# A change to a kernel

A Trainium2 kernel in raw Bass. Each change is traced through the code before it is run; then its result is given, and at the end why.

## The inputs

From the reference program:

~~~python
D_MODEL = 2048
BATCH = 1
SEQ = 256
DEPTH = 2
GRID_W = 64
CTX_LEN = 256
HEAD_DIM = 128
A_Q_HEADS = 8
A_KV_HEADS = 2
B_Q_HEADS = 8
B_KV_HEADS = 2
WINDOW = 128
ATTN_BLOCK = 128
ROPE_THETA = 10000.0
AXIS_DIM = HEAD_DIM // 2
Q_WIDTH = (A_Q_HEADS + B_Q_HEADS) * HEAD_DIM
KV_WIDTH = (A_KV_HEADS + B_KV_HEADS) * HEAD_DIM
ATTN_IN_WIDTH = Q_WIDTH + 2 * KV_WIDTH
HYENA_ORDER = 2
HYENA_IN_WIDTH = (HYENA_ORDER + 1) * D_MODEL
SHORT_CONV = 3
FILTER_EMB = 33
FILTER_HIDDEN = 64
DECAY_TARGET = 1e-2
FAST_DECAY_PCT = 0.3
SLOW_DECAY_PCT = 1.5
MAX_DECAY = math.log(DECAY_TARGET) / FAST_DECAY_PCT
MIN_DECAY = math.log(DECAY_TARGET) / SLOW_DECAY_PCT
D_FF = 4 * D_MODEL
N_MOD = 6
N_ATTN_LAYERS = (DEPTH + 1) // 2
N_HYENA_LAYERS = DEPTH // 2
EPS = 1e-6
kernel_name = 'hybrid_swa_axial_hyena_dit_block'
_drawn_inputs = setup_inputs
def setup_inputs(seed: int = 0) -> dict:
    key = jax.random.key(seed)
    ks = iter(jax.random.split(key, 40))
    def nrm(shape, scale):
        return scale * jax.random.normal(next(ks), shape, jnp.float32)
    D = D_MODEL
    NA = N_ATTN_LAYERS
    NH = N_HYENA_LAYERS
    return {
        'x': nrm((BATCH, SEQ, D), 1.0),
        'c': nrm((BATCH, D), 1.0),
        'ctx': nrm((BATCH, CTX_LEN, D), 1.0),
        'c_ctx': nrm((D,), 1.0),
        'mod_w': nrm((DEPTH, D, N_MOD * D), 0.5 * D ** -0.5),
        'mod_b': nrm((DEPTH, N_MOD * D), 0.01),
        'norm_mix_g': 1.0 + nrm((DEPTH, D), 0.02),
        'norm_mlp_g': 1.0 + nrm((DEPTH, D), 0.02),
        'attn_w_in': nrm((NA, D, ATTN_IN_WIDTH), D ** -0.5),
        'attn_w_out': nrm((NA, Q_WIDTH, D), Q_WIDTH ** -0.5),
        'attn_sink': nrm((NA, A_Q_HEADS), 1.0),
        'attn_q_norm': 1.0 + nrm((NA, HEAD_DIM), 0.02),
        'attn_k_norm': 1.0 + nrm((NA, HEAD_DIM), 0.02),
        'hy_w_in': nrm((NH, D, HYENA_IN_WIDTH), D ** -0.5),
        'hy_b_in': nrm((NH, HYENA_IN_WIDTH), 0.01),
        'hy_conv_w': nrm((NH, SHORT_CONV, HYENA_IN_WIDTH), SHORT_CONV ** -0.5),
        'hy_conv_b': nrm((NH, HYENA_IN_WIDTH), 0.01),
        'hy_f_w1': nrm((NH, FILTER_EMB, FILTER_HIDDEN), FILTER_EMB ** -0.5),
        'hy_f_b1': nrm((NH, FILTER_HIDDEN), 0.1),
        'hy_f_freq1': 1.0 + nrm((NH, FILTER_HIDDEN), 0.02),
        'hy_f_w2': nrm((NH, FILTER_HIDDEN, FILTER_HIDDEN), FILTER_HIDDEN ** -0.5),
        'hy_f_b2': nrm((NH, FILTER_HIDDEN), 0.1),
        'hy_f_freq2': 1.0 + nrm((NH, FILTER_HIDDEN), 0.02),
        'hy_f_w3': nrm((NH, FILTER_HIDDEN, HYENA_ORDER * D), FILTER_HIDDEN ** -0.5),
        'hy_skip': nrm((NH, HYENA_ORDER, D), 0.5),
        'hy_w_out': nrm((NH, D, D), D ** -0.5),
        'hy_b_out': nrm((NH, D), 0.01),
        'mlp_w1': nrm((DEPTH, D, D_FF), D ** -0.5),
        'mlp_w2': nrm((DEPTH, D_FF, D), D_FF ** -0.5),
        'final_g': 1.0 + nrm((D,), 0.02),
    }
def setup_inputs(seed=0):
    import zlib
    import numpy as np
    out = dict(_drawn_inputs(seed))
    spreads = {}
    factors = {'norm_mix_g': 2.884,
     'norm_mlp_g': 4.523,
     'attn_sink': 64.0,
     'attn_q_norm': 8.0,
     'attn_k_norm': 8.0,
     'hy_b_in': 12.164,
     'hy_conv_b': 12.977,
     'hy_f_freq1': 4.704,
     'hy_f_freq2': 5.087,
     'hy_b_out': 200.0,
     'final_g': 24.79}
    for name, (base, spread) in spreads.items():
        noise = np.random.default_rng([zlib.crc32(name.encode()), seed]).standard_normal(out[name].shape)
        drawn = base * np.exp(spread * noise) if base else spread * noise
        out[name] = jnp.asarray(drawn.astype(out[name].dtype))
    for name, factor in factors.items():
        out[name] = (out[name] * factor).astype(out[name].dtype)
    return out
~~~

## The kernel

This version passes the check below. Parts that the changes do not touch are left out, as marked.

~~~python
import math
from contextlib import ExitStack
import numpy as np
import concourse.bass as bass
from concourse import mybir
P = 128
D = 2048
TOK = 256
KB = D // P
D_FF = 4 * D
GRID_W = 64
HEAD = 128
THETA = 10000.0
WINDOW = 128
EPS = 1e-6
QSCALE = HEAD ** -0.5
HEADS = 16
A_HEADS = 8
KV_HEADS = 4
KV_COL = HEADS * HEAD
# ... lines 21 to 26 left out
N_MOD = 6
UNIT_KB = 4
UNIT_COLS = 256
SLAB = 1024
RING = 4
# ... lines 32 to 39 left out
ds = bass.ds
# ... lines 41 to 48 left out
IDENT, SWAP, N_CONST = 0, P, 2 * P
# ... lines 50 to 53 left out
    ident = np.eye(P, dtype=f32)
    swap = np.zeros((P, P), f32)
# ... lines 56 to 87 left out
def build(nc, a):
    stack = ExitStack()
    def sem(name):
        return stack.enter_context(nc.semaphore(name))
    def sb(name, shape, dt=F32, scope=None):
        return (scope or stack).enter_context(nc.sbuf_tensor(name, shape, dt))
    with stack:
# ... lines 95 to 97 left out
        mod = sb("mod", [P, 2 * N_MOD * KB])
# ... lines 99 to 103 left out
        ones = sb("ones", [P, P])
        neg_sink = sb("neg_sink", [P, HEADS])
# ... lines 106 to 109 left out
        rs_k, rs_q = sb("rs_k", [P, 8]), sb("rs_q", [P, 2 * HEADS])
        rs_filter = sb("rs_filter", [P, 32])
        raw = sb("raw", [P, RING, UNIT_KB, UNIT_COLS])
        w_hi = sb("w_hi", [P, RING, UNIT_KB, UNIT_COLS], F32R)
        w_lo = sb("w_lo", [P, RING, UNIT_KB, UNIT_COLS], F32R)
        slab = sb("slab", [P, RING, SLAB])
# ... lines 116 to 121 stand in the diff
            hid_2 = sb("hid_2", [HID, TOK], scope=s)
            f_w = sb("f_w", [HID, 2 * HID + 4], scope=s)
            feats = sb("feats", [FILTER_EMB, TOK], scope=s)
            w3 = sb("w3", [HID, 2, 2, 512], scope=s)
            decay = sb("decay", [P, 2, 2, 512], scope=s)
            taps = sb("taps", [P, 2, 2, 512], scope=s)
            spec = sb("spec", [P, 4, 512], scope=s)
            acc_odd = sb("acc_odd", [P, 2, SLAB], scope=s)
            rows = sb("rows", [2, SLAB], scope=s)
            sum_sq = sb("sum_sq", [P, 4, 2 * TOK], scope=s)
            fwd0 = sb("fwd0", [P, 2, 2 * NFREQ], scope=s)
        with ExitStack() as mid:
# ... lines 134 to 143 stand in the diff
        with ExitStack() as s:
            hm = sb("hm", [P, 2, 4, TOK], scope=s)
            sq = sb("sq", [P, 2, 4, TOK], scope=s)
            rn = [sb(n, [P, 2 * TOK], scope=s) for n in ("rn_a", "rn_r", "rn_y")]
            rn.append(rn[1])
            xc = sb("xc", [P, KB, TOK], scope=s)
            rs_tok = sb("rs_tok", [P, 2 * TOK], scope=s)
        with ExitStack() as s:
# ... lines 152 to 158 stand in the diff
            h_spec = sb("h_spec", [P, 4, 512], scope=s)
            y_spec = sb("y_spec", [P, 2, 4, 256], scope=s)
            fwd = sb("fwd", [P, 2, 2 * NFREQ], scope=s)
            back = sb("back", [P, 4, TOK], scope=s)
        ps = stack.enter_context(nc.psum_tensor("ps", [P, 8, 512], F32))
        ps_all = ps[:].rearrange("p b n -> p (b n)")
        spec_dram = nc.dram_tensor("spec_dram", (8, P, 4, 512), F32, kind="Internal").ap()
        ident = const[:, IDENT:IDENT + P]
        swap = const[:, SWAP:SWAP + P]
        cos, sin = rope[:, COS:COS + TOK], rope[:, SIN:SIN + TOK]
        mask = rope[:, MASK:N_ROPE].rearrange("p (h b k) -> p h b k", h=KV_HEADS, b=2)
        def vec(name, i=0, n=1):
            return vecs[:, ds(VECS[name] + i, n)]
        in_const, in_vecs, in_x, in_ctx = sem("in_const"), sem("in_vecs"), sem("in_x"), sem("in_ctx")
        in_fw, in_feats, in_fwd0 = sem("in_fw"), sem("in_feats"), sem("in_fwd0")
        in_rope = sem("in_rope")
# ... lines 175 to 177 left out
        unit_landed = [sem(f"unit_landed{j}") for j in range(RING)]
        slab_landed = [sem(f"slab_landed{j}") for j in range(RING)]
        hi_ready, split_ready = sem("hi_ready"), sem("split_ready")
        units_done = sem("units_done")
        lo_copied, psum_free = sem("lo_copied"), sem("psum_free")
# ... lines 183 to 191 left out
        rs_v, rs_root = sem("rs_v"), sem("rs_root")
        gains, normed, norm_hi, norm_ready = sem("gains"), sem("normed"), sem("norm_hi"), sem("norm_ready")
        x_hi_added = sem("x_hi_added")
        squared, hidden_hi, hidden_ready = sem("squared"), sem("hidden_hi"), sem("hidden_ready")
        centred, tapped = sem("centred"), sem("tapped")
# ... lines 197 to 203 stand in the diff
        scores, scored_v, row_max, exp_done, prob_v, probs_turned, probs_copied = (sem(n) for n in (
            "scores", "scored_v", "row_max", "exp_done", "prob_v", "probs_turned", "probs_copied"))
        scored_w, recip_v, v_copied = sem("scored_w"), sem("recip_v"), sem("v_copied")
        b_scaled = sem("b_scaled")
        head_out, head_hi, head_ready = sem("head_out"), sem("head_hi"), sem("head_ready")
        h_landed = sem("h_landed")
        turned, tok_ready, z_spec, spec_v, y_back = (sem(n) for n in (
            "turned", "tok_ready", "z_spec", "spec_v", "y_back"))
# ... lines 212 to 218 stand in the diff
        M_Q = 0
        M_KV, M_ATT = M_Q + 4, M_Q + 12
        M_OUT = M_ATT + 8
        M_MLP0 = M_OUT + 4
# ... lines 223 to 225 left out
        FIN_Q, FIN_KV, FIN_ATT, FIN_OUT, FIN_MLP0 = 1, 2, 3, 4, 5
        FIN_HY = FIN_MLP0 + 8
        FIN_HOUT = FIN_HY + 4
        half = SLAB // P
        class Slabs:
            def __init__(self, layer, halves, per, m4, first_kb=0):
                self.layer, self.halves, self.per, self.m4, self.kb0 = layer, halves, per, m4, first_kb
            def each(self, i, j0, n):
                nh = len(self.halves)
                for j in range(j0, j0 + n):
                    kb = self.kb0 + i * (self.per // nh) + j // nh
                    first = isinstance(kb, int) and kb == 0
                    yield j % RING, self.m4 + i * (self.per // RING) + j // RING, kb, j % nh, self.halves[j % nh], first
        def sp_slabs(e, sl, i, j0, n):
            for slot, m4, kb, _, h, _ in sl.each(i, j0, n):
                e.wait_ge(slabs_used, 4 * m4 + slot + 1)
                e.dma_start(slab[:, slot, :], a["mod_w"][sl.layer, ds(kb * P, P), ds(h * SLAB, SLAB)]
                            ).then_inc(slab_landed[slot], 16)
        def sp_iter(e, T, w, row, col, i, sl):
            for n in range(8):
                e.wait_ge(split_ready, 8 * T + n - 3)
                src = w[ds(row + (n % 4) * UNIT_KB * P, UNIT_KB * P), ds(col + (n // 4) * UNIT_COLS, UNIT_COLS)]
                e.dma_start(raw[:, n % RING], src.rearrange("(k p) n -> p k n", p=P)
                            ).then_inc(unit_landed[n % RING], 16)
# ... lines 250 to 255 stand in the diff
        def sp_call(e, T, n, w, row, col, sl):
            with e.Fori(0, n) as i:
                sp_iter(e, T + i, w, row, col + i * 512, i, sl)
        def pe_iter(e, T, tile, ready, ctx_tile=None, stats=None, before=None):
            for n in range(8):
# ... lines 261 to 265 left out
                e.wait_ge(hi_ready, 8 * T + n + 1)
                if ready:
                    e.wait_ge(*ready(n % 4))
                if n % 4 == 0:
                    e.wait_ge(psum_free, 2 * T + g - 1)
                for kk in range(UNIT_KB):
                    kb = (n % 4) * UNIT_KB + kk
# ... lines 273 to 277 left out
                e.wait_ge(split_ready, 8 * T + n + 1)
                for kk in range(UNIT_KB):
                    kb = (n % 4) * UNIT_KB + kk
                    for fb in range(2):
                        for t, bank in ((tile, 2 * g + fb), (ctx_tile, 4 + 2 * g + fb)):
                            if t is not None:
# ... lines 284 to 300 stand in the diff
            e.wait_ge(unit_landed[n % RING], 16 * (2 * T + n // 4 - 1))
            e.wait_ge(units_done, 8 * T + n - 3)
            e.activation(w_hi[:, n % RING], raw[:, n % RING], ACT.Copy).then_inc(hi_ready, 1)
        def dve_split(e, T, n):
            e.wait_ge(hi_ready, 8 * T + n + 1)
            e.tensor_tensor(w_lo[:, n % RING], raw[:, n % RING], w_hi[:, n % RING].bitcast(F32),
                            ALU.subtract).then_inc(split_ready, 1)
        def dve_slabs(e, sl, i, j0, n):
            for slot, m4, kb, ac, _, first in sl.each(i, j0, n):
                e.wait_ge(slab_landed[slot], 16 * (m4 + 1))
                scale = silu[:, ds(kb, 1)]
                if first:
                    e.tensor_scalar(acc[:, ac], slab[:, slot], scale, None, ALU.mult).then_inc(slabs_used, 1)
                else:
# ... lines 315 to 324 stand in the diff
        class Readout:
            def bank(self, g, part):
                return ps[:, 2 * g:2 * g + 2, part * TOK:(part + 1) * TOK]
            def act_wait(self, e, T, g):
                e.wait_ge(units_done, 8 * T + 4 * g + 4)
                e.wait_ge(psum_free, 2 * T + g - 1)
            def act_head(self, e, T, g):
                self.act_wait(e, T, g)
                e.activation(lo_sum[:, g], self.bank(g, 1), ACT.Copy).then_inc(lo_copied, 1)
# ... lines 334 to 337 left out
        class Queries(Readout):
            def __init__(self, i):
                self.i = i
            def act_head(self, e, T, g):
                self.act_wait(e, T, g)
                e.activation(lo_sum[:, g], self.bank(g, 1), ACT.Copy, scale=QSCALE).then_inc(lo_copied, 1)
            def dve_head(self, e, T, g):
# ... lines 345 to 353 stand in the diff
                self.act_wait(e, T, g)
                e.activation(lo_sum[:, g], self.bank(g, 1), ACT.Copy)
# ... lines 356 to 365 stand in the diff
                self.ready = {G1: FIN_KV, G2: FIN_MLP0, G3: FIN_HY - 1, G4: FIN_HOUT}[gate] + 2
            def act_head(self, e, T, g):
                self.act_wait(e, T, g)
                e.wait_ge(mod_ready, self.ready)
                for fb in range(2):
                    f = 4 * self.i + 2 * g + fb
                    bias = gate_bias[:, ds(f, 1)] if self.bias else 0.0
                    ins = e.activation(lo_sum[:, g, fb], ps[:, 2 * g + fb, TOK:2 * TOK], ACT.Identity,
                                       bias=bias, scale=mod[:, ds(self.gate + f, 1)])
                ins.then_inc(lo_copied, 1)
            def dve_head(self, e, T, g):
                e.wait_ge(lo_copied, 2 * T + g + 1)
                for fb in range(2):
                    f = 4 * self.i + 2 * g + fb
                    xf = x[:, ds(f, 1), :]
                    ins = e.scalar_tensor_tensor(xf, ps[:, 2 * g + fb:2 * g + fb + 1, 0:TOK],
                                                 mod[:, ds(self.gate + f, 1)], xf, ALU.mult, ALU.add)
                ins.then_inc(x_hi_added, 1)
                e.wait_ge(x_hi_added, self.n_out + 2 * self.i + g + 1)
                xg = x[:, ds(4 * self.i + 2 * g, 2), :]
                e.tensor_tensor(xg, xg, lo_sum[:, g], ALU.add).then_inc(psum_free, 1)
        class Hidden(Readout):
            def __init__(self, i, n_hid):
                self.i, self.n = i, n_hid
            def dve_head(self, e, T, g):
                e.wait_ge(lo_copied, 2 * T + g + 1)
                e.tensor_tensor(sum_sb[:, g], self.bank(g, 0), lo_sum[:, g], ALU.add).then_inc(psum_free, 1)
                e.wait_ge(psum_free, 2 * T + g + 1)
                e.scalar_tensor_tensor(sum_sb[:, g], sum_sb[:, g], 0.0, sum_sb[:, g],
                                       ALU.max, ALU.mult).then_inc(squared, 1)
            def act_tail(self, e, T, g):
                e.wait_ge(squared, self.n + 2 * self.i + g + 1)
                e.activation(alt[:, ds(4 * self.i + 2 * g, 2), 0:TOK], sum_sb[:, g], ACT.Copy).then_inc(hidden_hi, 1)
# ... lines 399 to 404 left out
            def __init__(self, part, col, n):
                self.part, self.col, self.n = part, col, n
            def act_head(self, e, T, g):
                self.act_wait(e, T, g)
                for fb in range(2):
                    ins = e.activation(lo_sum[:, g, fb], ps[:, 2 * g + fb, TOK:2 * TOK], ACT.Identity,
                                       bias=vec("b_in", self.col + 2 * g + fb))
                ins.then_inc(lo_copied, 1)
            def dve_head(self, e, T, g):
                e.wait_ge(lo_copied, 2 * T + g + 1)
                e.tensor_tensor(sum_sb[:, g], self.bank(g, 0), lo_sum[:, g], ALU.add).then_inc(psum_free, 1)
# ... lines 416 to 433 left out
        def act_iter(e, T, prev, cur, norm=None, ctx_chunk=None, stats=None, after_unit=None):
            for n in range(8):
                act_split(e, T, n)
                if norm and n < 4:
                    act_norm_hi(e, norm[0], norm[4], n)
                if ctx_chunk is not None and n == 5:
                    act_norm_hi(e, 1, alt, ctx_chunk)
                if stats is not None and n == 5:
                    act_stats(e, *stats, T - 1)
                if after_unit:
                    after_unit(n)
                if n == 0 and prev:
                    prev.act_tail(e, T - 1, 0)
                if n == 3 and prev:
                    prev.act_head(e, T - 1, 1)
                if n == 4 and prev:
                    prev.act_tail(e, T - 1, 1)
                if n == 7:
                    cur.act_head(e, T, 0)
        def act_flush(e, T, r):
            r.act_tail(e, T, 0)
            r.act_head(e, T, 1)
            r.act_tail(e, T, 1)
        def dve_iter(e, T, prev, cur, i, sl, finish=None, norm=None, ctx_chunk=None, after_unit=None):
            for n in range(8):
                if norm and n < 4:
                    dve_normalise(e, *norm[:4], n)
                if ctx_chunk is not None and n == 5:
                    dve_normalise(e, *NORM_CTX[:4], ctx_chunk)
                dve_split(e, T, n)
                if norm and n < 4:
                    dve_norm_lo(e, norm[0], norm[4], n)
                if ctx_chunk is not None and n == 5:
                    dve_norm_lo(e, 1, alt, ctx_chunk)
                if after_unit:
                    after_unit(n)
                if n == 0 and prev:
                    prev.dve_tail(e, T - 1, 0)
                if n == 3:
                    if finish:
                        dve_finish(e, *finish)
                    if prev:
                        prev.dve_head(e, T - 1, 1)
                if n == 4 and prev:
                    prev.dve_tail(e, T - 1, 1)
                if n >= 4 and sl:
                    r = sl.per // 4
                    dve_slabs(e, sl, i, (n - 4) * r, r)
                if n == 7:
                    cur.dve_head(e, T, 0)
        def dve_flush(e, T, r):
            r.dve_tail(e, T, 0)
            r.dve_head(e, T, 1)
            r.dve_tail(e, T, 1)
        def act_call(e, T, n, prev, kind, norm=None, k=None):
# ... lines 489 to 494 left out
        def dve_call(e, T, n, prev, kind, sl, finish=None, norm=None):
# ... lines 496 to 517 left out
        def dve_rsqrt(e, r, sums, n, scale, eps, out, *waits, temps=(rs_a, rs_r, rs_y, rs_t)):
            for w in waits:
                e.wait_ge(*w)
            A, R, Y, Tm = (t[:, 0:n] for t in temps)
            e.tensor_scalar(A, sums, scale, eps, ALU.mult, ALU.add).then_inc(rs_v, 1)
            e.wait_ge(rs_v, 6 * r + 1)
            e.reciprocal(R, A).then_inc(rs_v, 1)
            e.wait_ge(rs_root, r + 1)
            e.tensor_tensor(Tm, Y, Y, ALU.mult).then_inc(rs_v, 1)
            e.wait_ge(rs_v, 6 * r + 3)
            e.tensor_tensor(Tm, Tm, A, ALU.mult).then_inc(rs_v, 1)
            e.wait_ge(rs_v, 6 * r + 4)
            e.tensor_scalar(Tm, Tm, -0.5, 1.5, ALU.mult, ALU.add).then_inc(rs_v, 1)
            e.wait_ge(rs_v, 6 * r + 5)
            e.tensor_tensor(out, Y, Tm, ALU.mult).then_inc(rs_v, 1)
            e.wait_ge(rs_v, 6 * r + 6)
        def act_root(e, r, n, temps=(rs_a, rs_r, rs_y, rs_t)):
            e.wait_ge(rs_v, 6 * r + 2)
            e.activation(temps[2][:, 0:n], temps[1][:, 0:n], ACT.Sqrt).then_inc(rs_root, 1)
# ... lines 537 to 585 left out
        SL_KV = Slabs(0, [5, 6], 16, M_KV)
# ... lines 587 to 595 left out
        def mod_col(layer, half_):
            return layer * N_MOD * KB + half_ * HB
# ... lines 598 to 602 left out
        def _(e):
# ... lines 604 to 609 left out
            with e.Fori(0, 2) as cc:
                for par in range(2):
                    c = 2 * cc + par
                    for j in range(16):
# ... lines 614 to 622 left out
                        if j in (4, 7):
                            name, dst, signal = (("x", x, in_x), ("ctx", xc, in_ctx))[j // 7]
                            e.dma_start(dst[:, ds(4 * c, 4), :], a[name][:, ds(4 * c, 4), :]).then_inc(signal, 16)
            for j in range(START_RING):
                e.wait_ge(start_free[j], 4 * 2 + 1)
# ... lines 628 to 635 stand in the diff
            sp_call(e, T_OUT, 4, a["attn_w_out"], 0, 0, SL_OUT)
            def mlp(layer, T, q_, sl_up, sl_down):
                sp_call(e, T, 4, a[f"mlp_w1_{layer}"], 0, q_ * D, sl_up)
                sp_call(e, T + 4, 4, a[f"mlp_w2_{layer}"], q_ * D, 0, sl_down)
            mlp(0, T_MLP0, 0, SL_UP0, sl_mlp0(0, 1))
            with e.Fori(1, w_ff) as q_:
# ... lines 642 to 663 left out
        def _(e):
            e.sem_inc(units_done, 8)
            e.sem_inc(taps_mm, 4)
            e.sem_inc(mod_cols, 1)
# ... lines 668 to 685 left out
            with e.Fori(0, 2) as cc:
                for par in range(2):
                    c = 2 * cc + par
                    for o in range(2):
# ... lines 690 to 695 left out
                        for tb in range(2):
                            mm = e.matmul(ps[:, tb, :], hid_2[:, tb * P:(tb + 1) * P], w3[:, par, o, :],
                                          start=True, stop=True)
                        mm.then_inc(taps_mm, 1)
# ... lines 700 to 708 left out
                        for f in range(4):
                            e.wait_ge(spec_copied, 4 * (2 * c + o) + f + 1)
                            for kb in range(2):
                                mm = e.matmul(ps[:, 2 + f % 2, :], fwd0[:, kb, f * P:(f + 1) * P], taps[:, o, kb, :],
                                              start=(kb == 0), stop=(kb == 1))
                            mm.then_inc(spec_mm, 1)
# ... lines 715 to 718 left out
                    for w in range(2):
                        for b in range(half):
# ... lines 721 to 723 left out
                            mm = e.matmul(out, rows[:, b * P:(b + 1) * P], ident[0:2, w:w + 1],
                                          start=False, stop=True)
                    mm.then_inc(start_turned, 1)
            e.wait_ge(sq_summed, 10)
            for c in range(4):
                mm = e.matmul(ps[:, 1, :], ones[:], sum_sq[:, c, :], start=(c == 0), stop=(c == 3))
            mm.then_inc(square_sums, 8)
            e.wait_ge(start_summed, 5)
            with e.Fori(0, 4) as i:
# ... lines 733 to 777 stand in the diff
                    e.wait_ge(q_v, 3 * pair)
                e.matmul(ps[:, 0, :], swap, q[:, ds(2 * pair, 2), :], start=True, stop=True).then_inc(q_swapped, 1)
            def pe_step(kv, i, last=False):
                n = 8 * kv + i
                if i < 8:
                    if i % 4 == 0:
                        e.wait_ge(q_v, 3 * (2 * kv + i // 4) + 3)
                    if after(n, 2):
                        e.wait_ge(exp_done, n - 1)
                    e.matmul(ps[:, 1 + i % 2, :], q_rot[:, i // 4, i // 2 % 2, (i % 2) * P:(i % 2 + 1) * P],
                             kt[:, ds(kv, 1), :], start=True, stop=True).then_inc(scores, 1)
# ... lines 789 to 792 left out
                if after(n, 3) and i < 11:
# ... lines 794 to 796 left out
                    for kc in range(4):
                        mm = e.transpose(ps[:, 3 + (i + 1) % 2, kc * P:(kc + 1) * P],
                                         probs[:, (i - 3) % 4, kc * P:(kc + 1) * P], ident)
                    mm.then_inc(probs_turned, 1)
                if after(n, 5) and i % 2 == 1:
                    head = 4 * kv + (i - 5) // 2
                    if i == 5:
                        e.wait_ge(v_copied, kv + 1)
                    e.wait_ge(probs_copied, n - 3)
                    e.wait_ge(head_ready, head + 1)
                    at = (i - 5) // 2 % 2
                    for kc in range(4):
                        mm = e.matmul(ps[:, 5 + at, 0:TOK], v_now[:, kc, :], probs_t[:, at, kc, :],
# ... lines 810 to 903 left out
        def _(e):
            e.sem_inc(hi_ready, 8)
            e.sem_inc(lo_copied, 2)
            e.sem_inc(spec_copied, 2)
            e.wait_ge(in_vecs, 16)
            e.activation(silu_e[:], vec("c", 0, 2 * KB), ACT.Exp, scale=-1.0).then_inc(silu_exp, 1)
# ... lines 910 to 913 left out
            with e.Fori(0, 4) as c:
                for o in range(2):
                    e.wait_ge(spec_stored, 16 * (2 * c + o + 1))
                    for f in range(4):
                        e.wait_ge(spec_mm, 4 * (2 * c + o) + f + 1)
                        e.activation(spec[:, f], ps[:, 2 + f % 2, :], ACT.Copy).then_inc(spec_copied, 1)
# ... lines 920 to 927 left out
                    if o == 0:
                        e.wait_ge(sq_summed, 2 * c + 2)
                        for k, (src, landed) in enumerate(((x, in_x), (xc, in_ctx))):
                            e.wait_ge(landed, 16 * (c + 1))
                            e.activation(sq[:, k], src[:, ds(4 * c, 4), :], ACT.Square).then_inc(squares, 1)
                e.activation(rows[:].rearrange("w (b n) -> w b n", b=2), ps[0:2, 4:6, :], ACT.Copy).then_inc(rows_copied, 1)
            act_root(e, 0, 2 * TOK, rn)
# ... lines 935 to 956 stand in the diff
                    e.wait_ge(probs_turned, n - 2)
                    head = 4 * kv + (i - 3) // 2
                    if i % 2 == 1 and after(head, 2):
                        e.wait_ge(head_out, head - 1)
                    q_at = (i + 1) % 2
                    e.activation(probs_t[:, (i - 3) // 2 % 2, :, q_at * P:(q_at + 1) * P],
                                 ps[:, 3 + q_at, :].rearrange("p (k t) -> p k t", k=4), ACT.Copy).then_inc(probs_copied, 1)
                if after(n, 6) and i % 2 == 0:
                    head, at = 4 * kv + (i - 6) // 2, (i - 6) // 2 % 2
                    e.wait_ge(head_out, head + 1)
                    e.activation(alt[:, ds(head, 1), 0:TOK], ps[:, 5 + at:6 + at, 0:TOK], ACT.Copy).then_inc(head_hi, 1)
                if i < 8:
# ... lines 969 to 972 left out
                    e.activation(probs[:, i % 4, :], ps[:, 1 + i % 2, :], ACT.Exp, bias=m[:, 0:1],
                                 scale=rs_q[:, ds(n, 1)], accum_out=m[:, 1:2])
                    e.activation(m[:, 2:3], vec("sink", 4 * kv + i // 2), ACT.Exp, bias=m[:, 0:1]).then_inc(exp_done, 1)
                if after(n, 1) and i < 9:
                    e.wait_ge(recip_v, n)
                    p_ = probs[:, (i - 1) % 4, :]
                    e.activation(p_, p_, ACT.Identity, scale=sm[:, (i - 1) % 2, 3:4]).then_inc(prob_v, 1)
# ... lines 980 to 986 stand in the diff
                h0, n_out = 32 * layer + 8 * q_, (OUT_M0, OUT_M1)[layer] + 8 * q_
                norm = NORM_MLP[layer] if prev is None else None
                r = act_call(e, T, 4, prev, lambda i: Hidden(i, h0), norm)
# ... lines 990 to 1006 left out
            def hyena(c, norm=None):
                prev = None
                def copy_turned(o, hf):
                    e.wait_ge(turned, 2 * (2 * c + o) + hf + 1)
                    e.activation(z_tok[:, hf].rearrange("p a n -> p (a n)"), ps[:, 4 - 2 * o + hf, :],
                                 ACT.Copy).then_inc(tok_ready, 1)
# ... lines 1013 to 1042 left out
        def _(e):
# ... lines 1044 to 1082 left out
            with e.Fori(0, 2) as cc:
                for par in range(2):
# ... lines 1085 to 1112 left out
                    for w, dst in enumerate((mod, mod_ctx)):
                        ins = e.tensor_tensor(dst[:, ds(half * c, half)], ps[:, 4, w * half:(w + 1) * half],
                                              vec("mod_b", half * c, half), ALU.add)
                    ins.then_inc(start_summed, 1)
            e.wait_ge(start_summed, 5)
            e.sem_inc(mod_ready, 1)
            dve_rsqrt(e, 0, ps[:, 1, :], 2 * TOK, 1.0 / D, EPS, rs_tok[:], (square_sums, 8), temps=rn)
            dve_rsqrt(e, 1, tap_sums[:], 32, 1.0, EPS, rs_filter[:], (rows_copied, 4))
            e.wait_ge(mod_ready, 2)
            dve_gain(e, 1, gain[:, 0:KB], mods(0, 1), vec("mix_g", 0, KB))
# ... lines 1123 to 1138 stand in the diff
                e.tensor_tensor(q_sin[:], ps[:, bank, :].rearrange("p (a t) -> p a t", a=2), sin_b, ALU.mult)
                e.tensor_tensor(dst, src, tb_, ALU.mult).then_inc(done, 1)
# ... lines 1141 to 1163 stand in the diff
                cos_b = cos.rearrange("p (a t) -> p a t", a=1).to_broadcast([P, 2, TOK])
                e.tensor_tensor(q_sin[:], ps[:, 0, :].rearrange("p (a t) -> p a t", a=2), sin_b, ALU.mult).then_inc(q_v, 1)
                e.tensor_tensor(q_rot[:, at], hq, cos_b, ALU.mult).then_inc(q_v, 1)
                e.wait_ge(q_v, 3 * pair + 2)
                e.tensor_tensor(q_rot[:, at], q_rot[:, at], q_sin[:], ALU.add).then_inc(q_v, 1)
                e.wait_ge(q_v, 3 * pair + 3)
            def dve_step(kv, i, last=False):
                n = 8 * kv + i
                if i < 8:
# ... lines 1173 to 1176 left out
                    part = s_[:, (1 - i % 2) * P:(2 - i % 2) * P]
                    e.tensor_tensor(part, part, mask[:, ds(kv, 1), i % 2, :], ALU.add).then_inc(scored_v, 1)
# ... lines 1179 to 1195 left out
                if after(n, 6) and i % 2 == 0:
                    head, at = 4 * kv + (i - 6) // 2, (i - 6) // 2 % 2
# ... lines 1198 to 1338 left out
~~~

## The check

Each version is built for the chip and then run in the instruction-level simulator with its race detector on. The run must end, and the outputs must be finite and agree with the reference within bounds. A version can fail by a data race, a semaphore race, a deadlock, NaN or inf, wrong values, a read of memory that it has not written, or a refusal by the build. The simulator fills memory that was never written with NaN and refuses most reads of bytes that still belong to an earlier tile.

## Change 1, to the kernel above

~~~diff
--- before.py
+++ after.py
@@ -116,6 +116,8 @@
         acc = sb("acc", [P, 2, SLAB])
         lo_sum = sb("lo_sum", [P, 2, 2, TOK])
         sum_sb = sb("sum_sb", [P, 2, 2, TOK])
+        k_sq = sum_sb[:].rearrange("p a b t -> p (a b) t")
+        q_sin = lo_sum[:, 0]
         with ExitStack() as early:
             s = early
             hid_a, hid_k, hid_1 = (sb(n, [HID, TOK], scope=s) for n in ("hid_a", "hid_k", "hid_1"))
@@ -134,10 +136,7 @@
             s = mid
             probs = sb("probs", [P, 4, 512], scope=s)
             probs_t = sb("probs_t", [P, 2, 4, TOK], scope=s)
-            k_sq = probs_t[:, 0]
             q_rot = sb("q_rot", [P, 2, 2, TOK], scope=s)
-            q_sin = sb("q_sin", [P, 2, TOK], scope=s)
-            v = sb("v", [P, KV_HEADS, 4, HEAD], scope=s)
             v_now = sb("v_now", [P, 4, HEAD], scope=s)
         lat = sb("lat", [P, KB, 2 * TOK], F32R)
         alt = sb("alt", [P, KB, 2 * TOK], F32R)
@@ -152,7 +151,7 @@
             rope = sb("rope", [P, N_ROPE], scope=s)
             q = sb("q", [P, HEADS, TOK], scope=s)
             kt = sb("kt", [P, KV_HEADS, 2 * TOK], scope=s)
-            vt = sb("vt", [P, KV_HEADS, 2 * TOK], scope=s)
+            v = sb("v", [P, 4, KV_HEADS * HEAD], scope=s)
         with ExitStack() as s:
             u = sb("u", [P, 3, 4, TOK], scope=s)
             z_tok = sb("z_tok", [P, 2, 2, 256], scope=s)
@@ -197,7 +196,7 @@
         hid_mm, hid_v, hid_sin = sem("hid_mm"), sem("hid_v"), sem("hid_sin")
         taps_mm, taps_ready = sem("taps_mm"), sem("taps_ready")
         spec_mm, spec_copied, spec_stored = sem("spec_mm"), sem("spec_copied"), sem("spec_stored")
-        vt_turned, v_ready = sem("vt_turned"), sem("v_ready")
+        v_ready = sem("v_ready")
         k_swapped, k_v, k_squared, kq_sums, k_spread = (sem(n) for n in (
             "k_swapped", "k_v", "k_squared", "kq_sums", "k_spread"))
         q_swapped, q_v = sem("q_swapped"), sem("q_v")
@@ -212,7 +211,7 @@
         conv_v = [sem("conv_v0"), sem("conv_v1")]
         z_hi, z_ready = sem("z_hi"), sem("z_ready")
         stored = [sem(f"stored{c}") for c in range(4)]
-        T_Q, T_KV, T_OUT, T_MLP0 = 1, 5, 7, 11
+        T_Q, T_K, T_V, T_OUT, T_MLP0 = 1, 5, 6, 7, 11
         T_HY = T_MLP0 + 32
         T_HOUT = T_HY + 12
         T_MLP1 = T_HOUT + 4
@@ -250,6 +249,16 @@
                 if sl and n >= 4:
                     r = sl.per // 4
                     sp_slabs(e, sl, i, (n - 4) * r, r)
+        def value_unit(buf, n):
+            return buf[:, n % RING].rearrange("p (k a) n -> p k (a n)", k=2)
+        def sp_values(e, T, w, col, sl):
+            for n in range(8):
+                e.wait_ge(split_ready, 8 * T + n - 3)
+                src = w[2 * n * P:2 * (n + 1) * P, col:col + 4 * HEAD]
+                e.dma_start(value_unit(raw, n), src.rearrange("(k p) n -> p k n", p=P)
+                            ).then_inc(unit_landed[n % RING], 16)
+                if n >= 4:
+                    sp_slabs(e, sl, 1, (n - 4) * 4, 4)
         def start_slot(j):
             j %= START_RING
             return slab[:, j] if j < RING else raw[:, j - RING].rearrange("p k n -> p (k n)")
@@ -284,17 +293,38 @@
                                 mm = e.matmul(ps[:, bank, 0:TOK], w_lo[:, n % RING, kk, fb * P:(fb + 1) * P],
                                               t[:, kb, 0:TOK], start=False, stop=(kb == KB - 1))
                 mm.then_inc(units_done, 1)
+        V_BANKS = (4, 5, 0, 1)
+        def pe_values(e, T, after_unit):
+            for n in range(8):
+                hi, lo = value_unit(w_hi, n), value_unit(w_lo, n)
+                e.wait_ge(hi_ready, 8 * T + n + 1)
+                if n == 0:
+                    e.wait_ge(psum_free, 2 * T_K + 1)
+                for kk in range(2):
+                    kb = 2 * n + kk
+                    for part in range(2):
+                        for tb, bank in enumerate(V_BANKS):
+                            act = (lat, alt)[tb // 2][:, kb, ds(part * TOK + tb % 2 * P, P)]
+                            e.matmul(ps[:, bank, :], act, hi[:, kk, :], start=(kb == 0 and part == 0), stop=False)
+                e.wait_ge(split_ready, 8 * T + n + 1)
+                for kk in range(2):
+                    kb = 2 * n + kk
+                    for tb, bank in enumerate(V_BANKS):
+                        act = (lat, alt)[tb // 2][:, kb, ds(tb % 2 * P, P)]
+                        mm = e.matmul(ps[:, bank, :], act, lo[:, kk, :], start=False, stop=(kb == KB - 1))
+                mm.then_inc(units_done, 1)
+                after_unit(n)
         def pe_call(e, T, n, tile, ready, k=None):
             pe_iter(e, T, tile, ready(0))
             with e.Fori(1, n) as i:
                 pe_iter(e, T + i, tile, ready(i), None, None if k is None else (k, i - 1))
-        def pe_finish(e, sl_count, fin, n_acc):
+        def pe_finish(e, sl_count, fin, n_acc, bank=4):
             e.wait_ge(slabs_used, 4 * sl_count + 4)
             e.wait_ge(mod_ready, fin + 1)
             for h in range(n_acc):
                 for b in range(half):
                     at = h * half + b
-                    mm = e.matmul(ps[:, 4, at:at + 1], acc[:, h, b * P:(b + 1) * P], ones[:, 0:1],
+                    mm = e.matmul(ps[:, bank, at:at + 1], acc[:, h, b * P:(b + 1) * P], ones[:, 0:1],
                                   start=True, stop=True)
             mm.then_inc(mod_cols, 1)
         def act_split(e, T, n):
@@ -315,10 +345,10 @@
                     e.wait_ge(slabs_used, 4 * m4 + slot + 5 - len(sl.halves))
                     e.scalar_tensor_tensor(acc[:, ac], slab[:, slot], scale, acc[:, ac],
                                            ALU.mult, ALU.add).then_inc(slabs_used, 1)
-        def dve_finish(e, fin, dests):
+        def dve_finish(e, fin, dests, bank=4):
             e.wait_ge(mod_cols, fin + 1)
             for h, at in enumerate(dests):
-                ins = e.tensor_tensor(mod[:, ds(at, half)], ps[:, 4, h * half:(h + 1) * half], vec("mod_b", at, half),
+                ins = e.tensor_tensor(mod[:, ds(at, half)], ps[:, bank, h * half:(h + 1) * half], vec("mod_b", at, half),
                                       ALU.add)
             ins.then_inc(mod_ready, 1)
             e.wait_ge(mod_ready, fin + 2)
@@ -345,9 +375,7 @@
                 e.wait_ge(lo_copied, 2 * T + g + 1)
                 e.scalar_tensor_tensor(q[:, ds(4 * self.i + 2 * g, 2), :], self.bank(g, 0), QSCALE, lo_sum[:, g],
                                        ALU.mult, ALU.add).then_inc(psum_free, 1)
-        class KeysValues(Readout):
-            def __init__(self, dst):
-                self.dst = dst
+        class Keys(Readout):
             def ctx_bank(self, g, part):
                 return ps[:, 4 + 2 * g:6 + 2 * g, part * TOK:(part + 1) * TOK]
             def act_head(self, e, T, g):
@@ -356,10 +384,21 @@
                 e.activation(sum_sb[:, g], self.ctx_bank(g, 1), ACT.Copy).then_inc(lo_copied, 1)
             def dve_head(self, e, T, g):
                 e.wait_ge(lo_copied, 2 * T + g + 1)
-                d = self.dst[:, 2 * g:2 * g + 2, :]
+                d = kt[:, 2 * g:2 * g + 2, :]
                 e.tensor_tensor(d[:, :, 0:TOK], self.bank(g, 0), lo_sum[:, g], ALU.add)
                 e.tensor_tensor(d[:, :, TOK:2 * TOK], self.ctx_bank(g, 0), sum_sb[:, g],
                                 ALU.add).then_inc(psum_free, 1)
+        class Values(Readout):
+            def act_head(self, e, T, g):
+                if g == 1:
+                    e.wait_ge(units_done, 8 * T + 8)
+                    for tb, bank in enumerate(V_BANKS):
+                        e.activation(v[:, tb], ps[:, bank, :], ACT.Copy).then_inc(v_ready, 1)
+                    e.sem_inc(lo_copied, 2)
+            def dve_head(self, e, T, g):
+                if g == 1:
+                    e.wait_ge(v_ready, 4)
+                    e.sem_inc(psum_free, 2)
         class Gated(Readout):
             def __init__(self, gate, i, n_out, bias=None):
                 self.gate, self.i, self.n_out, self.bias = gate, i, n_out, bias
@@ -628,8 +667,9 @@
             sp_call(e, T_Q, 4, a["attn_w_in"], 0, 0, SL_Q)
             e.wait_ge(norm_ready, 8)
             e.dma_start(rope[:], a["rope"]).then_inc(in_rope, 16)
-            sp_call(e, T_KV, 2, a["attn_w_in"], 0, KV_COL, SL_KV)
-            e.wait_ge(split_ready, 8 * (T_KV + 2))
+            sp_iter(e, T_K, a["attn_w_in"], 0, KV_COL, 0, SL_KV)
+            sp_values(e, T_V, a["attn_w_in"], KV_COL + KV_HEADS * HEAD, SL_KV)
+            e.wait_ge(split_ready, 8 * (T_V + 1))
             with e.Fori(0, KV_HEADS) as kv:
                 for j in range(RING):
                     sp_slabs(e, SL_ATT, kv, 2 * j, 2)
@@ -733,45 +773,49 @@
                 pe_iter(e, T_Q + i, lat, lambda j: (norm_ready, 1 + j))
             pe_finish(e, M_KV, FIN_Q, 1)
             e.wait_ge(mod_ready, FIN_Q + 2)
-            with e.Fori(0, 2) as i:
-                pe_iter(e, T_KV + i, lat, lambda j: (norm_ready, 5 + j), alt)
-            e.wait_ge(psum_free, 2 * (T_KV + 2))
-            pe_finish(e, M_ATT, FIN_KV, 2)
+            pe_iter(e, T_K, lat, lambda j: (norm_ready, 5 + j), alt)
+            def under_values(n):
+                if n == 1:
+                    e.wait_ge(psum_free, 2 * (T_K + 1))
+                if n in (1, 2):
+                    pr = n - 1
+                    e.wait_ge(b_scaled, 1 + pr)
+                    for h in range(2):
+                        mm = e.matmul(ps[:, 6 + pr, h * TOK:(h + 1) * TOK], swap,
+                                      kt[:, 2 * pr + h, 0:TOK], start=True, stop=True)
+                    mm.then_inc(k_swapped, 1)
+                if n == 2:
+                    for h in range(2):
+                        for c in range(4):
+                            e.wait_ge(k_squared, h + 1)
+                            tb = h * 4 + c
+                            mm = e.matmul(ps[:, 2, tb:tb + 1], k_sq[:, 2 * h + c // 2, (c % 2) * P:(c % 2 + 1) * P],
+                                          ones[:, 0:1], start=True, stop=True)
+                    mm.then_inc(kq_sums, 1)
+                if n in (4, 5):
+                    for hp in (2 * n - 8, 2 * n - 7):
+                        e.wait_ge(k_squared, 3 + hp)
+                        if hp == 0:
+                            e.wait_ge(rs_v, 6 * 2 + 1)
+                        for h in range(2):
+                            for tb in range(2):
+                                col = (2 * hp + h) * 2 + tb
+                                mm = e.matmul(ps[:, 2, 16 + col:17 + col], k_sq[:, 2 * (hp % 2) + h, tb * P:(tb + 1) * P],
+                                              ones[:, 0:1], start=True, stop=True)
+                        mm.then_inc(kq_sums, 1)
+                if n == 6:
+                    e.wait_ge(rs_v, 6 * 2 + 6)
+                    e.wait_ge(k_v, 4)
+                    for h in range(2):
+                        for c in range(4):
+                            mm = e.matmul(ps[:, 6 + h, c * P:(c + 1) * P],
+                                          rs_k[:, 4 * h + c:4 * h + c + 1].to_broadcast([P, P]),
+                                          ident, start=True, stop=True)
+                    mm.then_inc(k_spread, 1)
+            pe_values(e, T_V, under_values)
+            pe_finish(e, M_ATT, FIN_KV, 2, 3)
             e.wait_ge(mod_ready, FIN_KV + 2)
-            for h in range(KV_HEADS):
-                for tb in range(4):
-                    mm = e.transpose(ps[:, h, tb * P:(tb + 1) * P], vt[:, h, tb * P:(tb + 1) * P], ident)
-                mm.then_inc(vt_turned, 1)
-            for pr in range(2):
-                e.wait_ge(b_scaled, 1 + pr)
-                for h in range(2):
-                    mm = e.matmul(ps[:, 4 + pr, h * TOK:(h + 1) * TOK], swap,
-                                  kt[:, 2 * pr + h, 0:TOK], start=True, stop=True)
-                mm.then_inc(k_swapped, 1)
-            for h in range(2):
-                for c in range(4):
-                    e.wait_ge(k_squared, h + 1)
-                    tb = (h * 4 + c) % 8
-                    mm = e.matmul(ps[:, 6, tb:tb + 1], k_sq[:, 2 * h + c // 2, (c % 2) * P:(c % 2 + 1) * P],
-                                  ones[:, 0:1], start=True, stop=True)
-            mm.then_inc(kq_sums, 1)
-            for hp in range(4):
-                e.wait_ge(k_squared, 3 + hp)
-                if hp == 0:
-                    e.wait_ge(rs_v, 6 * 2 + 1)
-                for h in range(2):
-                    for tb in range(2):
-                        col = (2 * hp + h) * 2 + tb
-                        mm = e.matmul(ps[:, 6, 16 + col:17 + col], k_sq[:, 2 * (hp % 2) + h, tb * P:(tb + 1) * P],
-                                      ones[:, 0:1], start=True, stop=True)
-                mm.then_inc(kq_sums, 1)
-            e.wait_ge(rs_v, 6 * 2 + 6)
             e.wait_ge(v_ready, 4)
-            for h in range(2):
-                for c in range(4):
-                    mm = e.matmul(ps[:, h, c * P:(c + 1) * P], rs_k[:, 4 * h + c:4 * h + c + 1].to_broadcast([P, P]),
-                                  ident, start=True, stop=True)
-            mm.then_inc(k_spread, 1)
             e.wait_ge(k_v, 6)
             def swap_pair(pair):
                 if not isinstance(pair, int) or pair:
@@ -935,22 +979,23 @@
             act_root(e, 1, 32)
             e.wait_ge(spec_stored, 9 * 16)
             r = act_call(e, T_Q, 4, None, Queries, NORM_X)
-            act_iter(e, T_KV, r, KeysValues(kt))
-            act_iter(e, T_KV + 1, KeysValues(kt), KeysValues(vt))
-            act_flush(e, T_KV + 1, KeysValues(vt))
-            for h in range(2):
-                e.wait_ge(psum_free, 2 * (T_KV + 2))
-                e.activation(k_sq[:, 2 * h:2 * h + 2, :].rearrange("p a t -> p (a t)"), kt[:, 2 + h, :],
-                             ACT.Square).then_inc(k_squared, 1)
-            for hp in range(4):
-                e.wait_ge(kq_sums, 1 if hp < 2 else hp)
-                e.activation(k_sq[:, 2 * (hp % 2):2 * (hp % 2) + 2, :], q[:, A_HEADS + 2 * hp:A_HEADS + 2 * hp + 2, :],
-                             ACT.Square).then_inc(k_squared, 1)
-            for h in range(KV_HEADS):
-                e.wait_ge(vt_turned, h + 1)
-                e.activation(v[:, h].rearrange("p a d -> p (a d)"), ps[:, h, :], ACT.Copy).then_inc(v_ready, 1)
-            act_root(e, 2, 8)
-            act_root(e, 3, 16)
+            act_iter(e, T_K, r, Keys())
+            def under_values(n):
+                if n == 4:
+                    e.wait_ge(psum_free, 2 * (T_K + 1))
+                    for h in range(2):
+                        e.activation(k_sq[:, 2 * h:2 * h + 2, :].rearrange("p a t -> p (a t)"), kt[:, 2 + h, :],
+                                     ACT.Square).then_inc(k_squared, 1)
+                if n == 6:
+                    act_root(e, 2, 8)
+                if n == 7:
+                    for hp in range(4):
+                        e.wait_ge(kq_sums, 1 if hp < 2 else hp)
+                        e.activation(k_sq[:, 2 * (hp % 2):2 * (hp % 2) + 2, :],
+                                     q[:, A_HEADS + 2 * hp:A_HEADS + 2 * hp + 2, :], ACT.Square).then_inc(k_squared, 1)
+                    act_root(e, 3, 16)
+            act_iter(e, T_V, Keys(), Values(), after_unit=under_values)
+            act_flush(e, T_V, Values())
             def act_step(kv, i, last=False):
                 n = 8 * kv + i
                 if after(n, 3) and i < 11:
@@ -980,7 +1025,7 @@
                 if i == 4:
                     if after(kv, 1):
                         e.wait_ge(head_out, 4 * kv)
-                    e.activation(v_now[:], v[:, ds(kv, 1)].rearrange("p a k d -> p (a k) d"), ACT.Copy).then_inc(v_copied, 1)
+                    e.activation(v_now[:], v[:, :, ds(kv * HEAD, HEAD)], ACT.Copy).then_inc(v_copied, 1)
             all_steps(e, act_step)
             def mlp(layer, q_, prev, k=None):
                 T = (T_MLP0, T_MLP1)[layer] + 8 * q_
@@ -1123,16 +1168,8 @@
             dve_gain(e, 2, gain[:, KB:2 * KB], mod_ctx[:, KB:2 * KB], vec("mix_g", 0, KB))
             r = dve_call(e, T_Q, 4, None, Queries, SL_Q, None, NORM_X)
             dve_finish(e, FIN_Q, [mod_col(0, 4)])
-            dve_iter(e, T_KV, r, KeysValues(kt), 0, SL_KV)
-            dve_iter(e, T_KV + 1, KeysValues(kt), KeysValues(vt), 1, SL_KV)
-            dve_flush(e, T_KV + 1, KeysValues(vt))
-            dve_finish(e, FIN_KV, [mod_col(0, 5), mod_col(0, 6)])
-            e.wait_ge(in_rope, 16)
+            dve_iter(e, T_K, r, Keys(), 0, SL_KV)
             qn, kn = vec("q_norm"), vec("k_norm")
-            e.tensor_scalar(neg_sink[:], vec("sink", 0, HEADS), -1.0, None, ALU.mult)
-            e.memset(rs_q[:, 0:2 * A_HEADS], 1.0).then_inc(b_scaled, 1)
-            e.wait_ge(k_squared, 2)
-            e.tensor_scalar(kt[:, 2:4, :], kt[:, 2:4, :], kn, None, ALU.mult).then_inc(b_scaled, 1)
             sin_b = sin.rearrange("p (a t) -> p a t", a=1).to_broadcast([P, 2, TOK])
             def rotate(dst, src, bank, done, n):
                 tb_ = cos.rearrange("p (a t) -> p a t", a=1).to_broadcast([P, 2, TOK])
@@ -1141,23 +1178,35 @@
                 e.wait_ge(done, n + 1)
                 e.tensor_tensor(dst, dst, q_sin[:], ALU.add).then_inc(done, 1)
                 e.wait_ge(done, n + 2)
-            e.wait_ge(k_swapped, 1)
-            rotate(kt[:, 0:2, 0:TOK], kt[:, 0:2, 0:TOK], 4, k_v, 0)
-            dve_rsqrt(e, 2, ps[:, 6, 0:8], 8, 1.0 / HEAD, EPS, rs_k[:], (kq_sums, 1))
-            e.wait_ge(k_swapped, 2)
-            rotate(kt[:, 2:4, 0:TOK], kt[:, 2:4, 0:TOK], 5, k_v, 2)
+            def under_values(n):
+                if n == 4:
+                    e.tensor_scalar(neg_sink[:], vec("sink", 0, HEADS), -1.0, None, ALU.mult)
+                    e.memset(rs_q[:, 0:2 * A_HEADS], 1.0).then_inc(b_scaled, 1)
+                    e.wait_ge(k_squared, 2)
+                    e.tensor_scalar(kt[:, 2:4, :], kt[:, 2:4, :], kn, None, ALU.mult).then_inc(b_scaled, 1)
+                if n == 5:
+                    e.wait_ge(in_rope, 16)
+                    e.wait_ge(k_swapped, 1)
+                    rotate(kt[:, 0:2, 0:TOK], kt[:, 0:2, 0:TOK], 6, k_v, 0)
+                if n == 6:
+                    dve_rsqrt(e, 2, ps[:, 2, 0:8], 8, 1.0 / HEAD, EPS, rs_k[:], (kq_sums, 1))
+                    e.wait_ge(k_swapped, 2)
+                    rotate(kt[:, 2:4, 0:TOK], kt[:, 2:4, 0:TOK], 7, k_v, 2)
+            dve_iter(e, T_V, Keys(), Values(), 1, SL_KV, after_unit=under_values)
             e.wait_ge(k_squared, 6)
             e.tensor_scalar(q[:, A_HEADS:HEADS, :], q[:, A_HEADS:HEADS, :], qn, None, ALU.mult).then_inc(b_scaled, 1)
-            dve_rsqrt(e, 3, ps[:, 6, 16:32], 16, 1.0 / HEAD, EPS * QSCALE * QSCALE, rs_q[:, 2 * A_HEADS:], (kq_sums, 5))
+            dve_rsqrt(e, 3, ps[:, 2, 16:32], 16, 1.0 / HEAD, EPS * QSCALE * QSCALE, rs_q[:, 2 * A_HEADS:], (kq_sums, 5))
             e.wait_ge(rs_v, 6 * 3 + 6)
             e.tensor_scalar(rs_q[:, 2 * A_HEADS:], rs_q[:, 2 * A_HEADS:], QSCALE, None, ALU.mult).then_inc(k_v, 1)
             e.wait_ge(k_spread, 1)
             for h in range(2):
                 kl, kc = kt[:, 2 + h, 0:TOK], kt[:, 2 + h, TOK:2 * TOK]
-                e.tensor_tensor(kl, kl, ps[:, h, 0:TOK], ALU.mult)
-                ins = e.tensor_tensor(kc, kc, ps[:, h, TOK:2 * TOK], ALU.mult)
+                e.tensor_tensor(kl, kl, ps[:, 6 + h, 0:TOK], ALU.mult)
+                ins = e.tensor_tensor(kc, kc, ps[:, 6 + h, TOK:2 * TOK], ALU.mult)
             ins.then_inc(k_v, 1)
             e.wait_ge(k_v, 6)
+            dve_flush(e, T_V, Values())
+            dve_finish(e, FIN_KV, [mod_col(0, 5), mod_col(0, 6)], 3)
             def rotate_pair(pair, at):
                 e.wait_ge(q_swapped, pair + 1)
                 hq = q[:, ds(2 * pair, 2), :]
~~~

### Trace

1. The hunks, in order.
 - SBUF: `k_sq` becomes a view of `sum_sb`, and `q_sin` becomes `lo_sum[:, 0]`. `mid` loses `q_sin` and `v`. `vt` is replaced by `v` `[P, 4, 512]`.
 - Semaphores: `vt_turned` goes. `T_K`=5 and `T_V`=6 replace `T_KV`.
 - SP: `value_unit` and `sp_values` are new (raw, slabs).
 - PE: `pe_values` uses banks 4, 5, 0, 1. `pe_finish` and `dve_finish` gain `bank`.
 - Readouts: `Keys` writes `kt`. `Values` copies four banks, incrementing `v_ready`, `lo_copied` and `psum_free`.
 - Calls: SP issues K then V. PE puts the K work under V in banks 6, 7 and 2, and the mod sums in bank 3. ACT and DVE get `under_values`. `v_now` reads a column slice.

2. Shapes of the value weights. `buf[:, n % RING]` is `[P, 4, 256]`, regrouped to `[P, 2, 512]`, and adjacent `a n` merge contiguously. The source rows 2nP..2(n+1)P give `[P, 2, 512]`. Columns start at 2048+512=2560 and end at 3072, the full width 2048+2·512. Eight units of two row blocks cover kb 0..15. The splits are elementwise over the whole slot, so the layout carries through.

3. The product. The stationary operand is `lat` or `alt` `[:, kb, 128 tokens]`; the moving operand is `hi[:, kk, :]`, 512 wide. Both are F32R and the output is exactly one bank. Terms are x_hi·w_hi, x_lo·w_hi (part 1 at offset TOK) and x_hi·w_lo. Each bank has one `start` at kb=0, part=0. The skill page "PSUM — Partial Sum Buffer" says a first matmul's flag clears bits in its own bank only, so the small matmuls in banks 2, 6 and 7 leave the four open groups alone.

4. Layout of V. Banks 4, 5 hold latent tokens 0-127 and 128-255; banks 0, 1 hold context tokens. `v[:, tb]` has tokens on partitions and kv·128+d on the free axis. `v[:, :, ds(kv * HEAD, HEAD)]` is `[P, 4, 128]`, matching `v_now` and the kc order of `kt` (latent, then context).

5. Are the V banks free at n=0? `psum_free` reaches 2T+g+1, so 11 after Keys g=0, which read banks 0, 1 and context banks 4, 5. PE waits `2 * T_K + 1` = 11. Keys g=1 uses 2, 3, 6, 7, read by ACT and DVE at n=3 of T_V. PE waits 12 in `under_values(1)` before touching any of those. Closed.

6. Does the early wait deadlock? For psum_free 12, DVE must reach n=3, with ACT at split 3 needing `units_done` 8·6+0=48, already reached at the end of T_K. PE's n=1 hook then needs `b_scaled` 1 from DVE n=4, whose split needs ACT split 4, which waits units_done 49: unit 0 is done. DVE n=4 then waits `k_squared` 2, which ACT gives at n=4 after psum_free 12. `b_scaled` 2 follows.

7. Middle trips. PE hook 2 needs b_scaled 2 and k_squared 2, then gives k_swapped 2 and kq_sums 1. ACT split 5 needs unit 1 (50), before hook 1. ACT split 6 needs unit 2 (51), after hook 1 only. DVE n=5 needs `in_rope`, issued before K, and k_swapped 1. DVE n=6 needs kq_sums 1 and the root; ACT issues `act_root(e, 2, 8)` after split 6, so hi_ready for DVE's split 6 is already on its way.

8. Last trips. ACT split 7 needs unit 3 (52), after hook 2, and raw 7. SP reaches raw 7 after slabs 8..11, which need slabs 4..7 used, supplied by DVE n=5. ACT at n=7 squares hp 0, 1 on kq_sums 1, giving k_squared 3, 4. PE hook 4 gives kq_sums 2, 3. ACT hp 2, 3 wait 2 and 3. PE hook 5 gives 4, 5. PE hook 6 needs rs_v 18 and k_v 4, both from DVE n=6. DVE split 7 comes afterwards and unit 7 completes. No cycle exists.

9. The tail. DVE waits k_squared 6, kq_sums 5, root 3 (ACT n=7) and k_spread 1 (hook 6). Then `Values.dve_head` waits v_ready 4. ACT's flush waits units_done 56, which needs nothing later from DVE. PE's `pe_finish` needs slabs_used through DVE n=7 and mod_ready 3 from FIN_Q. DVE's finish waits mod_cols, then PE passes mod_ready 4, v_ready 4 and k_v 6. k_v counts 2+2+1+1=6.

10. Is `sum_sb` safe as `k_sq`? Keys g=1 is the last earlier reader, and ACT waits psum_free 12 before its first Square. ACT overwrites halves 0 and 1 after kq_sums 1, half 0 again after 2, half 1 again after 3; each matches the PE reads that ended. `Values` touches neither buffer. The regroup gives `[P, 4, TOK]`, the same shape as before.

11. Is `lo_sum[:, 0]` safe as `q_sin`? Keys g=0 used it on ACT and DVE before psum_free 11. The next ACT writer is T_OUT g=0, behind units_done 60, itself behind the attention matmuls and so behind the `q_v` waits. `q_sin[:]` on a view keeps `[P, 2, TOK]`.

12. PSUM sharing by bank. Bank 2: DVE reads columns 0:8 on kq_sums 1; PE writes columns 16 onward only after rs_v 13, the completion of that read. Banks 6 and 7: the rotations read them, and PE rewrites after k_v 4. DVE's spread reads and its bank 2 read end by k_v 6. Bank 3: freed at psum_free 12, read by `dve_finish`, then guarded by mod_ready 4. Banks 4, 5, 0, 1: PE reuses them after v_ready 4.

13. `kt` and `q`. Rotation of `kt[:, 0:2]` follows k_swapped 1; scaling of `kt[:, 2:4]` follows k_squared 2, itself behind psum_free 12. PE's second swap waits b_scaled 2. DVE scales `q` only after k_squared 6, when ACT has read it.

14. Does `lat` get damaged while V still reads it? Old `mid` was 8+8+4+2+8+2=32 KiB and `lat` is also 32 KiB, opened after `mid` closes, so they appear to overlap. The remaining `mid` tensors (`probs`, `probs_t`, `q_rot`, `v_now`) are first written behind `q_swapped` or `scores`, which PE issues after v_ready 4 and hence after unit 7. `k_sq`, `v` and `q_sin`, which now are written during or near V, no longer live there. `v` takes the 8 KiB of `vt`, so later offsets stay.

15. The bare increments. ACT's `sem_inc(lo_copied, 2)` gives 14; DVE's wait for 12 precedes it through psum_free 12. DVE's `sem_inc(psum_free, 2)` gives 14 after v_ready 4, when PE and ACT have passed their waits for 12. The "PSUM — Partial Sum Buffer" page warns that a sequencer increment is no completion signal; here the `v_ready` wait supplies the completion, since `v_ready` rides on the copies. T_OUT waits 13 and 15 as before.

16. Slabs and constants. SL_KV with i=0 and 1 takes 32 slabs, eight m4 steps, 4 to 12=`M_ATT`. SP's final wait is 8·7=56, the same number as before. ACT reads `v` into `v_now` behind `scores`, which follow PE's v_ready 4. The `Readout` tail methods are in left-out lines; the diff leaves those bodies unchanged.

17. Forecast: no fault was found. The riskiest new access is the Square into `sum_sb` under the V pass, closed by `e.wait_ge(psum_free, 2 * (T_K + 1))`. The riskiest schedule point is PE hook 4 waiting on ACT's n=7 squares, closed by split 7 needing only unit 3. The version should pass.

Verdict before the run: it passes the check (chance of passing: 87 in 100).

### Result

The version passed the check. It also gave the right result on a Trainium2 chip.

## Why change 1 passed

A near version deadlocked:

~~~text
DeadlockException: Deadlock detected!
simulate(): machine quiescent with 40 timeline(s) still parked — deadlock:
  core 0 I-13066: parked on SemWait { wait: SyncWait { sync_type: semaphore, id: 125, ant_name: Some("lo_copied"), wait_mode: sem_ge_imm, wait_value: Some(15), wait_reg: None }, receive_overhead_ns: 7 }
  core 0 I-16368: parked on SemWait { wait: SyncWait { sync_type: semaphore, id: 96, ant_name: Some("barrier_Pool_Activation_PE_DVE_SP_gather"), wait_mode: sem_ge_imm, wait_value: Some(4), wait_reg: None }, receive_overhead_ns: 8 }
[cut]
~~~

From that version to this one:

~~~diff
--- before.py
+++ after.py
@@ -395,4 +395,5 @@
                     for tb, bank in enumerate(V_BANKS):
                         e.activation(v[:, tb], ps[:, bank, :], ACT.Copy).then_inc(v_ready, 1)
+                    e.sem_inc(lo_copied, 2)
             def dve_head(self, e, T, g):
                 if g == 1:
~~~

The easiest place to break is the semaphore count around `Values`, which no longer makes one `lo_copied` increment per half. Every later readout waits for an absolute count, `e.wait_ge(lo_copied, 2 * T + g + 1)`. `Keys` at T_K = 5 brings the count to 12. The value pass, T_V = 6, owes two more. `e.sem_inc(lo_copied, 2)` in `Values.act_head` pays them, giving 14, and the first T_OUT head adds one, giving 15. T_OUT = 7 with g = 0 waits for exactly 15.

The near version lacks only that line. Its count stands at 12 after the value pass. The first T_OUT head raises it to 13 and the g = 1 head can raise it to 14, but PE's next pass waits for `psum_free` 15, which only the parked DVE can pay, so 15 is never reached. The message shows I-13066 parked on `lo_copied` with wait_value 15, which is likely the DVE head of T_OUT. The barrier wait printed beside it is likely an engine waiting for the others.

The bulk increment is also late enough: ACT issues it after `units_done` 56, which needs DVE's last split, and DVE passed its wait for 12 before that. It does not stand for the copies' completion. `v_ready`, attached to each copy, does that before DVE pays `psum_free`. The deciding rule, one payment per awaited count, comes from the code, and the near run's message confirms it.

The trace in hindsight. Step 15 decides it: it counts `lo_copied` to 14, takes the completion from `v_ready`, and has T_OUT wait for 15, the value in the near run's message. Steps 6 to 9 close the cross-engine waits, and recounting gives the same 48, 49, 52 and 56 for `units_done`, 18 for `rs_v` and 6 for `k_v`. Steps 10 and 11 close the reuse of `sum_sb` and `lo_sum`. Step 14 rests in part on left-out step bodies for the first writes into `mid`, and step 16 on left-out tails. The pass settles both doubts for the simulator, and the right result on the chip agrees for that run.

To carry over. When a pass with its own readout replaces one whose semaphores are awaited at counts computed from the pass index, add up what the new readout pays on each such semaphore and compare it with the next pass's first wait. Check too that a bulk payment comes after the last earlier wait and that real completion rides on the copies themselves.
